# A change to a kernel

A Trainium2 kernel in raw Bass. Each change is traced through the code before it is run; then its result is given, and at the end why.

## The inputs

From the reference program:

~~~python
D_MODEL = 1024
BATCH = 1
SEQ = 256
DEPTH = 1
CHUNK = 64
Q_BLOCK = 128
HEAD_DIM = 64
D_MIX = D_MODEL
SB_HEADS = 8
SB_WIDTH = SB_HEADS * HEAD_DIM
RW_WIDTH = D_MIX - SB_WIDTH
RW_HEADS = RW_WIDTH // HEAD_DIM
DECAY_LORA = 64
AAA_LORA = 64
GATE_LORA = 128
RW_PROJ = 3 * RW_WIDTH + DECAY_LORA + AAA_LORA + GATE_LORA
PROJ_WIDTH = 3 * SB_WIDTH + RW_PROJ
D_FF = 2816
FFN_HALF = 0.5
RMS_EPS = 1e-6
LNX_EPS = 64e-5
GRID_W = 64
CTX_LEN = 256
EPS = 1e-6
N_HEADS = 8
HEAD_DIM_2 = D_MODEL // 16
QK_W = N_HEADS * 2 * HEAD_DIM_2
V_W = N_HEADS * 2 * HEAD_DIM_2
ATTN_SCALE = HEAD_DIM_2 ** -0.5
ROT_FREQS = HEAD_DIM_2 // 4
ROPE_BASE = 10000.0
LAMBDA_STD = 0.1
F_GROUPS = 4
F_GROUP_DIM = D_MODEL // 8
F_W = F_GROUPS * F_GROUP_DIM
Q_OFF = 0
K_OFF = Q_OFF + QK_W
V_OFF = K_OFF + QK_W
F_OFF = V_OFF + V_W
GA_OFF = F_OFF + F_W
GF_OFF = GA_OFF + D_MODEL
PROJ_W = GF_OFF + D_MODEL
N_GROUPS = 4
EXPERTS_PER_GROUP = 4
N_EXPERTS = N_GROUPS * EXPERTS_PER_GROUP
def setup_inputs(seed=0):
    out = dict(first_inputs(seed))
    for name, value in second_inputs(seed + 1).items():
        if name != "x":
            out[name + "_2"] = value
    return out
def setup_inputs(seed=0):
    import zlib
    import numpy as np
    out = dict(_drawn_inputs(seed))
    spreads = {}
    factors = {'sb_q_norm': 3.624,
     'sb_k_norm': 3.914,
     'rw_w2': 5.597,
     'rw_a0': 3.681,
     'rw_k_k': 4.615,
     'rw_k_a': 3.308,
     'rw_ln_w': 3.91,
     'rw_ln_b': 8.0,
     'norm_ffn2': 3.319,
     'b_mod_2': 3.524,
     'norm1_g_2': 8.0,
     'norm2_g_2': 6.545,
     'lam_q1_2': 64.0,
     'lam_k1_2': 64.0,
     'lam_q2_2': 5.192,
     'lam_k2_2': 4.702,
     'subln_g_2': 8.0,
     'b_router_group_2': 8.0,
     'b_router_expert_2': 8.0,
     'final_g_2': 8.106}
    for name, (base, spread) in spreads.items():
        noise = np.random.default_rng([zlib.crc32(name.encode()), seed]).standard_normal(out[name].shape)
        drawn = base * np.exp(spread * noise) if base else spread * noise
        out[name] = __import__('jax').numpy.asarray(drawn.astype(out[name].dtype))
    for name, factor in factors.items():
        out[name] = (out[name] * factor).astype(out[name].dtype)
    return out
~~~

## The kernel

This version passes the check below. Parts that the changes do not touch are left out, as marked.

~~~python
from contextlib import ExitStack
import numpy as np
import concourse.bass as bass
from concourse import mybir
P = 128
F32 = mybir.dt.float32
F32R = mybir.dt.float32r
U32 = mybir.dt.uint32
ACT = mybir.ActivationFunctionType
ALU = mybir.AluOpType
AX_X = mybir.AxisListType.X
T = 256
# ... lines 13 to 17 left out
HD = 64
# ... lines 19 to 116 left out
def build(nc, a, out):
    ctx = ExitStack()
    with ctx:
# ... lines 120 to 163 left out
        for group, events in shared.items():
            count = 0
            for name, n in events:
                base[name] = (group, count)
                count += n
        def S(name):
            group = base.get(name, (name, 0))[0]
            if group not in sems:
                sems[group] = ctx.enter_context(nc.semaphore(group))
            return sems[group]
        def W(name, n):
            before = base.get(name, (name, 0))[1]
            return S(name), n + before if before else n
        def sb(name, shape):
            return ctx.enter_context(nc.sbuf_tensor(name, shape, F32))
# ... lines 179 to 192 left out
        ps = ctx.enter_context(nc.psum_tensor("ps", [P, 8, 512], F32))
# ... lines 194 to 345 left out
        f_t, four_t = tiles(14), tiles(14)
# ... lines 347 to 355 left out
        four_hi, four_lo = (AR(j).rearrange("p (k n) -> p k n", k=4) for j in (13, 14))
# ... lines 357 to 574 left out
        def _(pe):
# ... lines 576 to 579 left out
            def mm(out_, lhsT, rhs, start=True, stop=True, group=False):
                return pe.matmul(out_, lhsT, rhs, start=start, stop=stop, skip_group_check=group)
# ... lines 582 to 600 left out
            def outward(tag, bank, w_hi_, w_lo_, by, low_half=None):
                for k0 in range(0, KT, by):
                    ks = range(k0, k0 + by)
                    f_of = lambda w, k, f: w[:, k, f * P:(f + 1) * P]
                    out_ = lambda f: ps[:, bank, f * T:(f + 1) * T]
                    for k in ks:
                        pe.wait_ge(*W(tag + "_hi", k + 1))
                        for f in range(2):
                            mm(out_(f), f_of(w_hi_, k, f), h_hi[:, k, :], start=k == 0 and f == 0, stop=False, group=True)
                    if low_half is not None:
                        pe.wait_ge(*low_half[k0 // by])
                    for k in ks:
                        for f in range(2):
                            mm(out_(f), f_of(w_lo_, k, f), h_hi[:, k, :], start=False, stop=False, group=True)
                    for k in ks:
                        pe.wait_ge(*W(tag + "_lo", k + 1))
                        for f in range(2):
                            m = mm(out_(f), f_of(w_hi_, k, f), h_lo[:, k, :], start=False, stop=k == KT - 1, group=True)
# ... lines 619 to 622 left out
            def mm3(out_, w, h, start=True, stop=True, group=False):
                for i, j in ((0, 0), (1, 0), (0, 1)):
                    m = pe.matmul(out_, w[i], h[j], start=start and i + j == 0, stop=stop and j == 1,
                                  skip_group_check=group)
                return m
            def ffn(n0, tag):
                def half(n, bank, it, first=False):
# ... lines 630 to 651 left out
                    for f in range(2):
                        for k in range(KT):
                            m = mm3(ps[:, bank, f * T:(f + 1) * T],
# ... lines 655 to 657 left out
                def down(i, it=None):
# ... lines 659 to 663 left out
                    for f, t, hs_ in last_first(i == FFC - 1, range(2)):
                        for h in hs_:
                            m = mm3(ps[:, 4 + 2 * t + h, :],
                                    [z[:, i % 2, f, t * P:(t + 1) * P] for z in (hid_hi, hid_lo)],
                                    [w[:, f, h * 512:(h + 1) * 512] for w in (hi_rows(n), lo_rows(n))],
                                    start=i == 0 and f == 0, stop=i == FFC - 1 and f == 1, group=True)
# ... lines 670 to 691 left out
            def out_rows(n0, c, fs=range(2)):
                weight(n0 + c)
                for f, t, hs_ in last_first(c == 3, fs):
                    lhs = mix[c // 2][:, 2 * (c % 2) + f, :]
                    for h in hs_:
                        m = mm(ps[:, 4 + 2 * t + h, :], lhs[:, t * P:(t + 1) * P],
                               rows(n0 + c)[:, f, h * 512:(h + 1) * 512],
                               start=c == 0 and f == 0, stop=c == 3 and f == 1, group=True)
# ... lines 700 to 703 left out
            def mod_part(i):
# ... lines 705 to 713 left out
                for k in range(2):
                    for j in range(4):
                        m = mm(ps[32 * j:32 * j + 32, 6 + vec_ // 2 % 2, at_:at_ + 256], c_pad[:, 2 * part + k, :],
                               w[:, k, 256 * j:256 * j + 256], start=part == 0 and k == 0,
                               stop=part == 3 and k == 1, group=True)
# ... lines 719 to 745 left out
            def project(j, token_major=False):
# ... lines 747 to 756 left out
                for f in range(2):
                    for k in range(KT):
                        if token_major:
                            m = mm3(ps[:, j % 4, f * 256:(f + 1) * 256],
                                    [z[:, k, f * P:(f + 1) * P] for z in (h_hi, h_lo)], [z[:, k, :] for z in w],
                                    start=k == 0, stop=k == KT - 1)
                        else:
                            m = mm3(ps[:, j % 4, f * T:(f + 1) * T], [z[:, k, f * P:(f + 1) * P] for z in w],
# ... lines 765 to 837 left out
            def sb_scores(p):
# ... lines 839 to 841 left out
                for h in range(2):
                    rows_ = slice(h * HD, (h + 1) * HD)
                    mm(z_a[:, g, h, q, :], kn[rows_, p, 0:P], q_sb[rows_, p, :], start=q == 0, group=True)
                for h in range(2):
                    rows_ = slice(h * HD, (h + 1) * HD)
                    m = mm(z_b[:, h, p, :], kn[rows_, p, P:T], q_sb[rows_, p, P:T], start=p == 0, group=True)
                m.then_inc(S("sb_z"), 1)
            def sb_sums_a(g):
                pe.wait_ge(*W("sb_sp", 2 * g + 1))
                for q in range(2):
                    for h in range(2):
                        mm(z_a[:, g, h, q, :], C("neg_tri"), sb_a[:, g, h, q, :], start=False, group=True)
            def sb_sums_b(g):
                pe.wait_ge(*(W("sb_expo", 2) if g else W("sb_sp", 2)))
                for q in range(2):
                    for h in range(2):
                        sp_ = sb_b[:, h, 2 * g + q, :]
                        mm(z_a[:, g, h, q, P:T], C("neg_ones"), sp_, start=False, group=True)
                        m = mm(z_b[:, h, 2 * g + q, :], C("neg_tri"), sp_, start=False, group=True)
                m.then_inc(S("sb_sum"), 1)
            def sb_values(g):
                for q in range(2):
                    p = 2 * g + q
                    pe.wait_ge(*W("sb_att", 2 * g + 2))
                    for h in range(2):
                        o = ps[h * HD:(h + 1) * HD, 2 + g, q * T:(q + 1) * T]
                        v_ = v_sb[:, :, (2 * p + h) * HD:(2 * p + h + 1) * HD]
                        mm(o, v_[:, 0, :], sb_a[:, g, h, q, :], group=True)
                        m = mm(o[:, P:T], v_[:, 1, :], sb_b[:, h, p, :], start=False, group=True)
# ... lines 871 to 979 left out
            def product(j, group):
# ... lines 981 to 986 left out
                if group == "v":
                    for t in range(4):
                        for k in range(KT):
                            m = mm3(ps[:, b0 + t // 2, (t % 2) * 256:(t % 2 + 1) * 256],
                                    [z[:, t // 2, k, (t % 2) * P:(t % 2 + 1) * P] for z in (both_hi, both_lo)],
                                    [hi_cols(n)[:, k, :], lo_cols(n)[:, k, :]], start=k == 0, stop=k == KT - 1)
                else:
                    for f in range(2):
                        for k in range(KT):
                            if group == "k":
# ... lines 997 to 1001 left out
                            m = mm3(o, [w[:, k, f * P:(f + 1) * P] for w in (hi_cols(n), lo_cols(n))], h,
                                    start=k == 0, stop=k == KT - 1)
                m.then_inc(S("w_used"), 1)
            def keys(j, c, sem):
                n = N_WIN2 + j
                split_weight(n)
                for f in range(2):
                    for k in range(KT):
                        m = mm3(ps[:, (3 if c else 0) + j, f * T:(f + 1) * T],
# ... lines 1011 to 1024 left out
                pe.wait_ge(*W("roped_q", 4))
                pe.wait_ge(*W("roped_k", 4))
                for t in range(TT):
                    if h:
                        pe.wait_ge(*W("att_p", 2 * (2 * (h - 1) + t + 1)))
                    for i in range(2):
                        rows_ = slice(i * HD, (i + 1) * HD)
                        m = mm(ps[:, 4 + 2 * t + i, :], q_all[rows_, h, t * P:(t + 1) * P], k_all[rows_, h, :])
                    m.then_inc(S("att_s"), 1)
            def gate(h, f):
                n = N_GATES + h
                if f == 0:
                    split_weight(n)
                    pe.wait_ge(*W("w2_copied", 14 + h))
                for k in range(KT):
                    m = mm3(ps[:, 0, f * T:(f + 1) * T],
                            [w[:, k, f * P:(f + 1) * P] for w in (hi_cols(n), lo_cols(n))],
                            [z[:, 1, k, :] for z in (both_hi, both_lo)], start=k == 0, stop=k == KT - 1)
                if f:
                    m.then_inc(S("w_used"), 1)
            scores(0)
            pe.wait_ge(*W("lam_prod", 1))
            mm(ps[:, 1, 0:2], ones, small[:, 34:36]).then_inc(S("lam_sum"), 1)
            product(13, "f")
            def weights_by_key(h):
                for t in range(TT):
                    pe.wait_ge(*W("att_a", 2 * h + t + 1))
                    if h:
                        pe.wait_ge(*W("att_t", 2 * (h - 1) + t + 1))
                    for k in range(4):
                        m = pe.transpose(ps[:, 2 + t, k * P:(k + 1) * P], att[h % 2][:, t, k * P:(k + 1) * P], ident)
                    m.then_inc(S("att_turned"), 1)
            def values(h):
                pe.wait_ge(*W("att_t", 2 * h + 2))
                pe.wait_ge(*W("lam_exp", 1))
                if h:
                    pe.wait_ge(*W("heads_kept", h))
                for t in range(TT):
                    for k in range(4):
                        m = mm(ps[:, 1, t * P:(t + 1) * P], att_t[h % 2][:, k, t * P:(t + 1) * P],
                               v_all[:, k, h * P:(h + 1) * P], start=k == 0, stop=k == 3)
                m.then_inc(S("att_o"), 1)
            for h in range(8):
                if h + 1 < 8:
                    scores(h + 1)
                gate(h, 0)
                if h:
                    values(h - 1)
                weights_by_key(h)
                gate(h, 1)
            values(7)
            pe.wait_ge(*W("w2_copied", 14))
            pe.wait_ge(*W("att_t", 16))
            for t in (1, 0):
                if t == 0:
                    pe.wait_ge(*W("w2_copied", 22))
                    pe.wait_ge(*W("heads_kept", 8))
                for g in range(4):
                    m = mm(ps[:, 2 * t + g // 2, (g % 2) * T:(g % 2 + 1) * T], f_t[:, g, t * P:(t + 1) * P],
                           C("dft_d"))
                    if g % 2:
                        m.then_inc(S("dft_1"), 1)
            def turn_heads(j):
                pe.wait_ge(*W("heads_scaled", j + 1))
                for h in range(2 * j, 2 * j + 2):
                    for t in range(TT):
                        m = pe.transpose(ps[:, 4 + j, (h % 2) * T + t * P:(h % 2) * T + (t + 1) * P],
                                         heads[:, t, h, :], ident)
                m.then_inc(S("heads_turned"), 1)
            pe.wait_ge(*W("att_p", 32))
            turn_heads(0)
            turn_heads(1)
            pe.wait_ge(*W("dft_mid", 4))
            dft_n = C("dft_n").rearrange("p (t c n) -> p t c n", t=TT, c=2)
            for g in range(4):
                for t in range(TT):
                    for c in range(2):
                        m = mm(ps[:, g // 2, (g % 2) * T:(g % 2 + 1) * T], dft_mid[:, t, g, c * P:(c + 1) * P],
                               dft_n[:, t, c, :], start=t == 0 and c == 0, stop=t == 1 and c == 1)
                if g % 2:
# ... lines 1105 to 1119 stand in the diff
                split_weight(n)
                for f in range(2):
                    for k in range(KT):
                        if c == 0 and f == 0:
                            pe.wait_ge(*W("heads_lo", k // 2 + 1))
                        m = mm3(ps[:, 4 + c, f * T:(f + 1) * T],
                                [w[:, k, f * P:(f + 1) * P] for w in (hi_cols(n), lo_cols(n))],
                                [heads_hi[:, k, :], heads_lo[:, k, :]], start=k == 0, stop=k == KT - 1)
                m.then_inc(S("w_used"), 1)
            for c in range(4):
                n = N_O2 + c
                split_weight(n)
                pe.wait_ge(*W("y_mix_lo", c + 1))
                for f, t in [(f, t) for t in range(TT) for f in range(2)] if c == 3 else [
                        (f, t) for f in range(2) for t in range(TT)]:
                    for h in range(2):
                        m = mm3(ps[:, 2 * t + h, :],
                                [y[:, 2 * c + f, t * P:(t + 1) * P] for y in (y_mix_hi, y_mix_lo)],
                                [w[:, f, h * 512:(h + 1) * 512] for w in (hi_rows(n), lo_rows(n))],
                                start=c == 0 and f == 0, stop=c == 3 and f == 1, group=True)
                    if c == 3 and (f, t) == (1, 0):
                        m.then_inc(S("row_part"), 1)
                        pe.wait_ge(*W("route_shift", 1))
                        mm(ps[:, 7, 0:20], ones, shift_sum).then_inc(S("route_bias"), 1)
                m.then_inc(S("w_used"), 1)
            for t in range(TT):
                for c in range(2):
                    pe.wait_ge(*W("x4_done", 2 * t + c + 1))
                    if t == 1 and c == 1:
                        pe.wait_ge(*W("route_c0", 1))
                    quarter = x[:, t, c * 512:(c + 1) * 512].rearrange("q (p k) -> q k p", k=4)
                    for k in range(4):
                        m = pe.transpose(ps[:, 4 + 2 * t + c, k * P:(k + 1) * P], quarter[:, k, :], ident)
                    m.then_inc(S("n5_turned"), 1)
            pe.wait_ge(*W("route_w", 1))
            for t in range(TT):
                pe.wait_ge(*(W("n5_cols_v", 2) if t else W("n5_cols_a", 2)))
                for c in range(2):
                    for g in range(4):
                        m = mm(ps[32 * g:32 * g + 32, 2 * t, 0:P], w_gain[:, 4 * c + g, :],
                               x4_t[:, 4 * c + g, t * P:(t + 1) * P], start=c == 0, stop=c == 1, group=True)
                m.then_inc(S("logits_t"), 1)
            for t in range(TT):
                pe.wait_ge(*(W("logits_kept_v", 1) if t else W("logits_kept_a", 1)))
                m = mm(ps[:, 1, 32 * t:32 * t + 20], logits_t[:, t * P:(t + 1) * P], C("fold")[:, 0:20])
            m.then_inc(S("logits"), 1)
            pe.wait_ge(*W("x4_done", 4))
            for t in range(TT):
                for h in range(2):
                    m = mm(ps[:, 4 + 2 * t + h, :], ident, x[:, t, h * 512:(h + 1) * 512], stop=False, group=True)
            m.then_inc(S("gathered"), 1)
            pe.wait_ge(*W("chosen", 1))
            before = C("causal")[:, 0:P]
            sel = rt(4).rearrange("p (t e) -> p t e", t=TT)
            mm(ps[:, 1, 0:32], before, rt(4), stop=False)
            mm(ps[:, 1, 16:32], ones, sel[:, 0, :], start=False).then_inc(S("places"), 1)
            mm(ps[:, 0, 32:48], ones, sel[:, 0, :], stop=False)
            mm(ps[:, 0, 32:48], ones, sel[:, 1, :], start=False).then_inc(S("places"), 1)
            def scatter(n, h, sem=None):
                for t in range(TT):
                    for j, y in enumerate((y_hi, y_lo)):
                        if t == 0:
                            pe.wait_ge(*W(("y_hi", "y_lo")[j], n(h + 1, 2)))
                        m = mm(ps[:, 4 + 2 * t + h, :], pick_t[:, t, :], y[:, h, :], start=False, stop=False,
                               group=True)
                    if sem:
                        m.then_inc(S(sem), 1)
            def expert_weight(m, pair, u):
                sem, before = exp_loaded(m, u)
                each = 16 * len(exp_slot(m, u))
                pe.wait_ge(sem, pair * each + (before + each) if m < TWICE else nth(before + 16, pair, u, 16))
            def gather_two(ks):
                for k in ks:
                    for t in range(TT):
                        for z in (xn_hi, xn_lo):
                            m = mm(ps[:, 2 + k // 2 % 2, (k % 2) * T:(k % 2 + 1) * T], z[:, t, k * P:(k + 1) * P],
                                   pick[:, t].rearrange("p u n -> p (u n)"), start=t == 0 and z is xn_hi,
                                   stop=t == 1 and z is xn_lo)
                    if k % 2:
                        m.then_inc(S("gathered"), 1)
# ... lines 1200 to 1210 left out
            def turn(pair, u):
                n = lambda a, per=1: nth(a, pair, u, per)
                for w in range(2):
                    for c in range(2):
# ... lines 1215 to 1220 left out
                        for k in range(4):
                            for e in range(2):
                                m = mm(ps[e * SLOTS:(e + 1) * SLOTS, w, :],
                                       h_sel[:, 4 * c + k, 1 - u, e * SLOTS:(e + 1) * SLOTS], two[e][k],
                                       start=c == 0 and k == 0, stop=c == 1 and k == 3, group=True)
# ... lines 1226 to 1258 left out
                for c in range(2):
# ... lines 1260 to 1262 left out
                    for f, h in (((0, 0), (0, 1), (1, 0), (1, 1)), ((0, 0), (1, 0), (0, 1), (1, 1)))[c]:
                        for e in range(2):
                            m = mm(ps[e * SLOTS:(e + 1) * SLOTS, 2 + h, :],
                                   hs_t[:, 2 * c + f, e * SLOTS:(e + 1) * SLOTS],
                                   two[e][f][:, h * 512:(h + 1) * 512], start=c == 0 and f == 0,
                                   stop=c == 1 and f == 1, group=True)
# ... lines 1269 to 1283 left out
        def _(act):
# ... lines 1285 to 1315 left out
            def norm_cols_hi(tag, gain, ks=range(KT)):
                for k in ks:
# ... lines 1318 to 1653 left out
            for g in range(2):
# ... lines 1655 to 1659 left out
                f(four_hi[:, 2 * g:2 * g + 2, :], four_t[:, 2 * g:2 * g + 2, :], ACT.Copy).then_inc(S("four_hi"), 1)
# ... lines 1661 to 1709 left out
            def select(ks):
                for k in ks:
# ... lines 1712 to 1755 left out
        def _(v):
# ... lines 1757 to 1772 left out
            def norm_cols_lo(tag, gain, ks=range(KT)):
                for k in ks:
# ... lines 1775 to 1833 left out
            for g in range(2):
                half_ = slice(g * P, (g + 1) * P)
                tt(lo_cols(n)[:, :, half_], raw_cols(n)[:, :, half_], hi_cols(n)[:, :, half_], ALU.subtract).then_inc(
# ... lines 1837 to 1841 left out
            def mod_columns():
                for q, r, j, gain in ((0, 0, 0, None), (0, 1, 4, None), (1, 0, 1, "norm1_g_2"),
# ... lines 1844 to 1851 left out
                    else:
                        for h in range(2):
                            half_ = slice(h * HD, (h + 1) * HD)
                            turned = ps[half_, 1, 16 * (q - 2):16 * (q - 1)].rearrange(
                                "p (k c h) -> p c k h", k=4, c=2)[:, :, :, h]
                            two = lambda m: m.rearrange("p (c k) -> p c k", c=2)
                            m = tt(two(c_[half_]), turned, two(vec[half_, at_b:at_b + 8]), ALU.add)
# ... lines 1859 to 2066 left out
            split(N_WIN2)
            split(N_WIN2 + 1)
            add_rows("x3_done", N_FFN2 + 3 * FFC, 0.5)
            norm_rows("n4")
            split(N_WIN2 + 2)
            norm_cols("n4", lambda k: mod(1, k), lambda k: mod(0, k), 4)
            v.wait_ge(*W("n4_high", 1))
            tt(both_lo[:, 1], hall[:, 1], both_hi[:, 1], ALU.subtract).then_inc(S("n4_lo"), 1)
            l0 = VEC_AT["lam_q1_2"][0]
            tt(small[:, 34:36], vec[:, l0:l0 + 2], vec[:, l0 + 2:l0 + 4], ALU.mult).then_inc(S("lam_prod"), 1)
            ts(small[:, 44:45], V("subln_g_2"), 1.0 - LAM_INIT, None, ALU.mult).then_inc(S("head_gain"), 1)
            swap = list(range(16, 32)) + list(range(16))
            wide = lambda name: C(name).unsqueeze(1).broadcast_to([P, 2, T])
            for j in range(8):
                if j:
                    split(N_WIN2 + j + 2)
                g = j % 2
                v.wait_ge(*W("w2_copied", j + 1))
                link(v.stream_shuffle(rope_sh[g], rope_raw[g], swap))
                tt(rope_sh[g], rope_sh[g], wide("sin"), ALU.mult).then_inc(S("rope_part"), 1)
                tt(rope_raw[g], rope_raw[g], wide("cos"), ALU.mult).then_inc(S("rope_part"), 1)
                v.wait_ge(*W("rope_part", 2 * j + 2))
                if j < 4:
                    tt(k_all[:, 2 * j:2 * j + 2, T:2 * T], rope_raw[g], rope_sh[g], ALU.add).then_inc(
                        S("roped_k"), 1)
                    v.wait_ge(*W("roped_k", j + 1))
                    v.sem_inc(S("roped"), 1)
                else:
                    tt(q_all[:, 2 * (j - 4):2 * (j - 4) + 2, :], rope_raw[g], rope_sh[g], ALU.add).then_inc(
                        S("roped_q"), 1)
                    v.wait_ge(*W("roped_q", j - 3))
                    v.sem_inc(S("roped"), 1)
            for j in range(10, 15):
                split(N_WIN2 + j)
            def row_max(n):
                t = n % 2
                v.wait_ge(*W("att_s", n + 1))
                mx = small[:, 46 + 2 * t:48 + 2 * t]
                link(v.tensor_reduce(mx, ps[:, 4 + 2 * t:6 + 2 * t, :], AX_X, ALU.max))
                ts(small[:, 28 + 2 * t:30 + 2 * t], mx, -HD ** -0.5, None, ALU.mult).then_inc(S("att_max"), 1)
            def combine(n):
                h, t = n // 2, n % 2
                s_ = small[:, 36 + 2 * (n % 4):38 + 2 * (n % 4)]
                v.wait_ge(*W("att_p", 2 * n + 2))
                link(v.reciprocal(s_, s_))
                tt(s_[:, 1:2], s_[:, 1:2], small[:, 45:46], ALU.mult).then_inc(S("att_r"), 1)
                if n >= 4:
                    v.wait_ge(*W("att_turned", n - 3))
                o = att[h % 2][:, t, :]
                link(ts(o, probs[n % 4][:, 0, :], s_[:, 0:1], None, ALU.mult))
                v.wait_ge(*W("att_r", n + 1))
                stt(o, probs[n % 4][:, 1, :], s_[:, 1:2], o, ALU.mult, ALU.add).then_inc(S("att_a"), 1)
            row_max(0)
            row_max(1)
            v.wait_ge(*W("lam_exp", 1))
            link(tt(small[:, 45:46], small[:, 33:34], small[:, 32:33], ALU.subtract))
            link(ts(small[:, 45:46], small[:, 45:46], -LAM_INIT, None, ALU.add))
            split(N_GATES + 1)
            for n in range(16):
                combine(n)
                if n + 2 < 16:
                    row_max(n + 2)
                if n % 2 and 1 <= n // 2 < 7:
                    split(N_GATES + n // 2 + 1)
            def four_rest(g):
                v.wait_ge(*W("four_hi", g + 1))
                tt(four_lo[:, 2 * g:2 * g + 2, :], four_t[:, 2 * g:2 * g + 2, :], four_hi[:, 2 * g:2 * g + 2, :],
                   ALU.subtract).then_inc(S("four_lo"), 1)
            def heads_low(j):
                v.wait_ge(*W("heads_hi", j + 1))
                stt(heads_lo[:, 2 * j:2 * j + 2, :], ps[:, 4 + j, :].rearrange("p (f n) -> p f n", f=2), small[:, 44:45],
                    heads_hi[:, 2 * j:2 * j + 2, :], ALU.mult, ALU.subtract).then_inc(S("heads_lo"), 1)
            v.wait_ge(*W("heads_root", 1))
            link(v.reciprocal(heads_rms, heads_rms))
            by_head = heads_rms.rearrange("p (t h) -> p t h", t=TT)
            for j in range(4):
                pair = heads[:, :, 2 * j:2 * j + 2, :]
                tt(pair, pair, by_head[:, :, 2 * j:2 * j + 2].unsqueeze(3).broadcast_to([P, TT, 2, P]),
                   ALU.mult).then_inc(S("heads_scaled"), 1)
            v.wait_ge(*W("head_gain", 1))
# ... lines 2147 to 2154 stand in the diff
            split(N_AO)
            v.wait_ge(*W("gates_sig", 2))
            for c in range(2):
                v.wait_ge(*W("w_used", N_FO + c + 1))
                tt(y_mix[:, 4 * c:4 * c + 4, :], gf[:, 4 * c:4 * c + 4, :], banks(2 * c), ALU.mult).then_inc(
                    S("y_four"), 1)
            v.wait_ge(*W("gates_kept", 16))
            def gate_rows(c):
                n = N_O2 + c
                v.wait_ge(*W(f"w_in_slot{n % RING}", 16 * (n // RING + 1)))
                tt(rows(n), rows(n), gb[:, 0, :].unsqueeze(1).broadcast_to([P, 2, D]), ALU.mult).then_inc(
                    S("o2_gained"), 1)
            split(N_AO + 1)
            split(N_AO + 2)
            gate_rows(0)
            for c in range(4):
                s2 = slice(2 * c, 2 * c + 2)
                if c == 0:
                    split(N_AO + 3)
                v.wait_ge(*W("w_used", N_AO + c + 1))
                link(tt(ga[:, s2, :], ga[:, s2, :], ps[:, 4 + c, :].rearrange("p (f n) -> p f n", f=2), ALU.mult))
                tt(y_mix[:, s2, :], y_mix[:, s2, :], ga[:, s2, :], ALU.add).then_inc(S("y_mix"), 1)
                if c < 3:
                    gate_rows(c + 1)
                split(N_O2 + c)
                v.wait_ge(*W("y_mix_hi", c + 1))
                tt(y_mix_lo[:, s2, :], y_mix[:, s2, :], y_mix_hi[:, s2, :], ALU.subtract).then_inc(
                    S("y_mix_lo"), 1)
            v.wait_ge(*W("route_in", 80))
            v.wait_ge(*W("w_zero", 1))
            of_mod = lambda j: modc[:, 8 * j:8 * j + 8].unsqueeze(2).broadcast_to([P, KT, 20])
            tt(w_gain[:, :, 0:20], w_route, of_mod(3), ALU.mult).then_inc(S("route_w"), 1)
            link(tt(w_shift, w_route, of_mod(2), ALU.mult))
            link(v.tensor_reduce(shift_sum, w_shift.rearrange("p k n -> p n k"), AX_X, ALU.add))
            tt(shift_sum[0:1, :], shift_sum[0:1, :], row_f[:, 1024:1044], ALU.add).then_inc(S("route_shift"), 1)
            for t in range(TT):
                v.wait_ge(*(W("w_used", N_O2 + 4) if t else W("row_part", 7)))
                for h in range(2):
                    s = slice(h * 512, (h + 1) * 512)
                    tt(x[:, t, s], ps[:, 2 * t + h, :], x[:, t, s], ALU.add).then_inc(S("x4_done"), 1)
            for c in range(2):
                v.wait_ge(*W("n5_turned", 3 + c))
                v.tensor_copy(x4_t[:, 4 * c:4 * c + 4, P:2 * P],
                              ps[:, 6 + c, :].rearrange("p (k n) -> p k n", k=4)).then_inc(S("n5_cols_v"), 1)
            for t in range(TT):
                v.wait_ge(*W("n5_root", t + 1))
                v.reciprocal(rstd[:, t:t + 1], rstd[:, t:t + 1]).then_inc(S("n5_inv"), 1)
            v.wait_ge(*W("logits_t", 2))
            v.tensor_copy(logits_t[:, P:2 * P], ps[:, 2, 0:P]).then_inc(S("logits_kept_v"), 1)
            r16 = lambda j: rt(j).rearrange("p (t e) -> p t e", t=TT)
            r4 = lambda j: rt(j, 8).rearrange("p (t e) -> p t e", t=TT)
            r1 = lambda j: rt(j, 2)
            b16 = lambda m: m.unsqueeze(2).broadcast_to([P, TT, 16])
            b4 = lambda m: m.unsqueeze(2).broadcast_to([P, TT, 4])
            rev16 = C("rev").unsqueeze(1).broadcast_to([P, TT, 16])
            rev4 = C("rev")[:, 0:4].unsqueeze(1).broadcast_to([P, TT, 4])
            BIG = 1e30
            def step(ins):
                steps[0] += 1
                ins.then_inc(S("v_step"), 1)
                return steps[0]
            def after(n):
                v.wait_ge(*W("v_step", n))
            v.wait_ge(*W("logits", 1))
            v.wait_ge(*W("route_c0", 1))
            v.wait_ge(*W("n5_inv", 2))
            for t in range(TT):
                n = step(stt(logit[:, t, 0:20], ps[:, 1, 32 * t:32 * t + 20], rstd[:, t:t + 1], logit_bias, ALU.mult,
                             ALU.add))
            after(n)
            of_group, of_expert = logit[:, :, 0:4], logit[:, :, 4:20].rearrange("p t (g e) -> p t g e", g=4)
            rev44 = C("rev")[:, 0:4].unsqueeze(1).unsqueeze(1).broadcast_to([P, TT, 4, 4])
            e44 = lambda j: rt(j).rearrange("p (t g e) -> p t g e", t=TT, g=4)
            g8 = lambda j: rt(j, 8).rearrange("p (t g) -> p t g", t=TT)
            b44 = lambda j: g8(j).unsqueeze(3).broadcast_to([P, TT, 4, 4])
            e = step(v.tensor_reduce(g8(12), of_expert, AX_X, ALU.max))
            g = step(v.tensor_reduce(r1(2), of_group, AX_X, ALU.max))
            after(e)
            e = step(tt(e44(14), of_expert, b44(12), ALU.is_equal))
            after(g)
# ... lines 2235 to 2292 left out
            def select(ks):
                for k in ks:
# ... lines 2295 to 2396 left out
~~~

## The check

Each version is built for the chip and then run in the instruction-level simulator with its race detector on. The run must end, and the outputs must be finite and agree with the reference within bounds. A version can fail by a data race, a semaphore race, a deadlock, NaN or inf, wrong values, a read of memory that it has not written, or a refusal by the build. The simulator fills memory that was never written with NaN and refuses most reads of bytes that still belong to an earlier tile.

## Change 1, to the kernel above

~~~diff
--- before.py
+++ after.py
@@ -1105,15 +1105,16 @@
                     m.then_inc(S("dft_2"), 1)
             turn_heads(2)
             turn_heads(3)
-            pe.wait_ge(*W("four_lo", 2))
             for c in range(2):
                 split_weight(N_FO + c)
                 w = [z.rearrange("p (k n) -> p k n", k=4) for z in (hi(N_FO + c), lo(N_FO + c))]
-                for m_ in range(4):
-                    for k in range(4):
-                        m = mm3(ps[:, 2 * c + m_ // 2, (m_ % 2) * T:(m_ % 2 + 1) * T],
-                                [z[:, k, m_ * P:(m_ + 1) * P] for z in w], [four_hi[:, k, :], four_lo[:, k, :]],
-                                start=k == 0, stop=k == 3)
+                for g in range(2):
+                    pe.wait_ge(*W("four_lo", 2 if c else g + 1))
+                    for m_ in range(4):
+                        for k in (2 * g, 2 * g + 1):
+                            m = mm3(ps[:, 2 * c + m_ // 2, (m_ % 2) * T:(m_ % 2 + 1) * T],
+                                    [z[:, k, m_ * P:(m_ + 1) * P] for z in w], [four_hi[:, k, :], four_lo[:, k, :]],
+                                    start=k == 0, stop=k == 3, group=True)
                 m.then_inc(S("w_used"), 1)
             for c in range(4):
                 n = N_AO + c
@@ -2147,8 +2148,8 @@
             split(N_FO)
             heads_low(0)
             heads_low(1)
+            four_rest(0)
             split(N_FO + 1)
-            four_rest(0)
             four_rest(1)
             heads_low(2)
             heads_low(3)
~~~

### Trace

1. Hunks in order.
 - PE hunk: the single `pe.wait_ge(*W("four_lo", 2))` becomes a wait inside the loop, on 1 then 2 for c=0 and on 2 for c=1. The k loop of four is split into two halves g. Each half runs all four `m_`. `group=True` is added. Buffers touched: PSUM banks 0–3, `four_hi`, `four_lo`, the split weights N_FO and N_FO+1, and semaphore `four_lo`.
 - DVE hunk: `four_rest(0)` moves ahead of `split(N_FO + 1)`. It touches `four_lo[:, 0:2]` and semaphores `four_hi` and `four_lo`.

2. Do the halves read bytes that have been written? `four_rest(g)` waits for `four_hi` to reach g+1, then subtracts into `four_lo[:, 2*g:2*g+2, :]` and increments `four_lo`. PE with g=0 reads k=0,1 after count 1, and with g=1 it reads k=2,3 after count 2. ACT writes `four_hi[:, 2*g:2*g+2, :]` and increments `four_hi`, which DVE awaited before incrementing `four_lo`. Every operand is therefore ordered through the DVE increment. For c=1 both waits ask for 2, which is already met. The operand reads close there.

3. Does the DVE move create a cycle? `four_rest(0)` now needs `four_hi` at 1 before DVE runs `split(N_FO + 1)`. On PE, `split_weight(N_FO)` precedes the first `four_lo` wait, and DVE runs `split(N_FO)` earlier still. PE needs `split_weight(N_FO + 1)` only at c=1, and DVE reaches it after `four_rest(0)` without depending on any `w_used` of c=0 in the printed lines. `four_hi` 1 comes from ACT after `dft_2`, and PE finishes the `dft_2` products before `turn_heads(2)`. `turn_heads(2)` and `turn_heads(3)` wait for `heads_scaled`, which DVE increments before this region. ACT's order around `split` is left out; the printed lines show no cycle.

4. Is the semaphore arithmetic kept? `four_lo` still receives exactly two increments, in order, both from DVE. `w_used` is incremented once per c, after the last product. `W` adds a base for shared groups; the relative order of `heads_lo` and `four_lo` events is unchanged (heads 0 and 1, four 0 and 1, heads 2 and 3). The group table itself is left out.

5. Now the PSUM destinations. For c=0, `ps[:, 2 * c + m_ // 2, (m_ % 2) * T:...]` with T=256 gives:
 - m_=0: bank 0, columns 0–255
 - m_=1: bank 0, columns 256–511
 - m_=2: bank 1, columns 0–255
 - m_=3: bank 1, columns 256–511

 Each output has 128 partitions, so all four quadrants are written. One bank holds 512 fp32 columns, so two accumulation groups share each bank and all of its quadrants.

6. Do the old reads of those banks finish first? The `dft_2` products filled bank 0 (g=0,1) and bank 1 (g=2,3), with one `dft_2` increment per bank. The old wait for `four_lo` 2 came after both `four_hi` halves. The new one lets m_=2 write bank 1 after `four_lo` 1 only. If ACT evacuates bank 1 between its two `four_hi` increments, nothing printed orders that read before PE's write at g=0, m_=2. The evacuating lines are among those left out (1655–1659 or earlier), so this stays a possible race, not one the printed lines establish.

7. What do the start flags do? In `mm3`, the products are (0,0), (1,0), (0,1), and the flag is `start=start and i + j == 0`. Only the (0,0) product at k=0 starts a group. The Trainium skill's PSUM page states that such a first matmul clears the written bits, not the data, over the whole 2 KiB bank on the quadrants it writes. A later matmul without the flag overwrites wherever the bit is clear.

8. Old order, bank 0: m_=0 ran k=0..3 to completion. Then m_=1 at k=0 cleared the bits of columns 0–255 as well, but nothing was added to those columns afterwards. The data stayed intact, so the old order was safe.

9. New order, bank 0, c=0:
 - g=0, m_=0, k=0: the first product clears the bank and sets bits on columns 0–255. The other two products add. k=1 adds three more. Columns 0–255 now hold the sum over k=0,1.
 - g=0, m_=1, k=0: `start=True` again. Bits of the whole bank are cleared, columns 0–255 included, and bits of 256–511 are set. k=1 adds there.
 - g=1, m_=0, k=2: start is false and the bits of columns 0–255 are clear. The (0,0) product overwrites the sum over k=0,1 and sets the bits. The other two products and k=3 add onto it.
 - g=1, m_=1, k=2,3: its bits were set in g=0 and nothing has cleared them since. It accumulates correctly over all four k.

10. Does anything restore m_=0? No intervening matmul into bank 0 sets its bits: m_=2 and m_=3 go to bank 1. There m_=3's start strips m_=2 the same way. For c=1 banks 2 and 3 repeat the pattern. So m_=0 and m_=2 lose k=0 and k=1 for both c, which is half of the contraction in half of the output columns. `group=True` reaches `skip_group_check=group`, so the group check does not stop it. `out_rows` shows the contrast: it interleaves, but each destination fills a whole bank of its own.

11. Does the damage reach an output? DVE does `tt(y_mix[...], gf[...], banks(2 * c), ALU.mult)` after `w_used`, then adds the attention part. `y_mix` feeds the N_O2 products, which are added into `x`. The overwritten sums are finite, so no NaN arises. Losing two of four k chunks is far beyond rounding.

12. Weighing: operand order and semaphore counts close. A bank 1 race with ACT's evacuation is possible but hangs on unseen lines; if it exists, the detector would stop the run before the comparison. The loss of partial sums in the even `m_` groups is certain on every schedule from the printed lines. The forecast is finite but wrong values.

Verdict before the run: it gives wrong values (chance of passing: 2 in 100).

### Result

The version failed with a data race.

~~~text
PsumBankConflict: PSUM bank conflict (core 0): PE WRITE(ps) and the earlier Activation READ(ps) both use PSUM bank 1, partitions 0-31, and nothing orders them: the earlier instruction is Activation instruction #402 and engine PE is only synchronized with Activation instructions through #401.
Prior Instruction I-7998 : ACT Activation wait:S[pe_tail]>=6 out=[dt.float32@arena_set+14848:[[27648, 128], [1, 512]]] in=[dt.float32@ps_set+512:[[4096, 128], [1, 512]], 0, 1, 0] func=ActivationFunctionType.Copy  update:S[four_t]++1
Current Instruction I-6358 :  PE Matmult out=[dt.float32@ps_set+512:[[4096, 128], [1, 256]]] in=[dt.float32r@arena_r_53_set+13312:[[27648, 128], [1, 256]], dt.float32r@arena_r_53_set+256:[[27648, 128], [1, 128]]] start_tensor_calc=True stop_tensor_calc=False tile_size=(128, 128) tile_position=(0, 0) 
~~~

## Trying a fix

Step 6 named it: Activation instruction #402 reads bank 1 (`ps_set+512`, 512 columns), incrementing `four_t`; PE, ordered only through #401, writes there at c=0, g=0, m_=2. Bank 1 must wait for `four_lo` 2. Steps 9 and 10 give the start-flag loss, mended too.

~~~diff
--- before.py
+++ after.py
@@ -1111,9 +1111,9 @@
                 for g in range(2):
                     pe.wait_ge(*W("four_lo", 2 if c else g + 1))
-                    for m_ in range(4):
-                        for k in (2 * g, 2 * g + 1):
+                    for m_ in range(4 if c or g else 2):
+                        for k in range(4) if g and not c and m_ > 1 else (2 * g, 2 * g + 1):
                             m = mm3(ps[:, 2 * c + m_ // 2, (m_ % 2) * T:(m_ % 2 + 1) * T],
                                     [z[:, k, m_ * P:(m_ + 1) * P] for z in w], [four_hi[:, k, :], four_lo[:, k, :]],
-                                    start=k == 0, stop=k == 3, group=True)
+                                    start=k == 0 and m_ % 2 == 0, stop=k == 3, group=True)
                 m.then_inc(S("w_used"), 1)
             for c in range(4):
~~~

After `four_lo` 1 only bank 0 is written; bank 1 follows `four_lo` 2, as in the passing kernel. The even `m_` clears each bank once, and the odd `m_` finds clear bits and overwrites, so every group keeps k 0 to 3. Counts stay as they were. PE already passed the first `four_lo` wait, so `four_rest(0)` did not deadlock. What remains is a hazard on left-out ACT lines. Chance of passing: 90 in 100.

The patched version passed the check.

The pass confirms that the reported conflict is gone and that the sums agree; the patched version was not run on a chip. The patch cures both faults. It gives up early work on bank 1: at c=0, m_ 2 and 3 wait for the second half. "Bank 1 must wait for `four_lo` 2" is too strong: any order behind the read would do. The flag change and the later writes to bank 1 were not run separately.

## Why change 1 failed

A wait for one piece orders only the accesses that come, through program order and waits, before the increment that this piece's producer makes. Before the change `pe.wait_ge(*W("four_lo", 2))` stood ahead of every write of these products, and it followed both `four_hi` halves. The ACT lines that place the read of bank 1 before the second half are left out; that count 2 covers this read is borne out by the passes of the first kernel and of the patched one. A chip would be harmed where the accesses meet: the Trainium skill's PSUM page gives an error and wrong data.

The trace in hindsight. Step 6 found the right write: "The new one lets m_=2 write bank 1 after `four_lo` 1 only." It then left the race as "possible", and step 12, though it allowed that the detector "would stop the run before the comparison", ranked it below the overwritten sums because it "hangs on unseen lines". Two things speak against that ranking.

First, the race detector objects to a missing order, whatever the timing. The printed chain gives PE nothing about the second half at count 1, while `four_t[:, 2 * g:2 * g + 2, :]` in `for g in range(2)` shows the data handled by halves.

Second, on PE's own queue the m_=2 write belongs to g=0, and the first overwrite of a partial sum (m_=0, k=2) comes in g=1. The race is therefore met earlier.

On the start flags and the written bits, steps 7 to 10 stand by the PSUM page, as a second fault that the patched version does not have; its wrong sums were never run to a comparison. Step 12's forecast of wrong values is the step that failed.

To carry over. When a wait for the last of several pieces is split into waits per piece, list every operand read and every buffer or PSUM bank written after the first wait, and check that this count, or some other order, covers the earlier accesses of other engines that conflict with it; among several faults, rank an unordered access that the run executes ahead of wrong values that only the comparison would show, wherever it stands in the queue, since a race detector does not need the timing to go wrong and stops the run before the comparison.
